# Four-branch sequence mixer: two attentions, S5, HGRN, gated output, layer norm

A Trainium2 kernel in Tile, and a series of changes to it. Each change is traced through the code, then its result is given.

The kernel projects a 512 x 1024 input through fourteen 256-column weight groups, splitting inputs and weights into a float32r value and a float32r residual so that three matmuls per chunk approach fp32 accuracy. The string `ORDER` interleaves the projections with two generators, `s5_gen` and `hgrn_gen`, then runs attention per 128-row tile, the gates, the output projection and a layer norm. Weights arrive by DMA in raw tiles of 2 KiB per partition, GpSimd writes the rounded copy h, a subtraction writes the residual l, and the tensor engine accumulates in PSUM, which the scalar and vector engines empty. Tiles share slots by tag (`raw`, `wh`, `wl`, `big`, `qkt`, `vtt`, `gtt`), and a slot passes on when all accessors of its tile are done. Semaphores are generated from tracked tile accesses, while the DMA queue of the sync engine keeps the order of the code.

## The inputs

The reference program's inputs, by name, type and shape:

~~~text
x: float32 [1, 512, 1024]
w_in: float32 [1, 1024, 3584]
rel_bias: float32 [32, 8]
s5_a_re: float32 [1, 16, 64]
s5_a_im: float32 [1, 16, 64]
s5_log_dt: float32 [1, 16]
s5_b_re: float32 [1, 16, 64, 16]
s5_b_im: float32 [1, 16, 64, 16]
s5_c_re: float32 [1, 16, 16, 64]
s5_c_im: float32 [1, 16, 16, 64]
s5_d: float32 [1, 256]
s5_glu_w: float32 [1, 256, 256]
s5_glu_b: float32 [1, 256]
hgrn_lower: float32 [1, 256]
branch_gain: float32 [1, 1024]
w_out: float32 [1, 1024, 1024]
ln_g: float32 [1, 1024]
ln_b: float32 [1, 1024]
~~~

## The kernel

This version passes the check below.

~~~python
import math
from contextlib import ExitStack
import numpy as np
import concourse.bass as bass
import concourse.tile as tile
from concourse import mybir
from concourse.masks import make_identity
from concourse._compat import with_exitstack
F32 = mybir.dt.float32
F32R = mybir.dt.float32r
I32 = mybir.dt.int32
BF16 = mybir.dt.bfloat16
AF = mybir.ActivationFunctionType
OP = mybir.AluOpType
PSUM = bass.MemoryType.PSUM
S = 512
D = 1024
NK = 8
W = 256
ALPHA = 2.0 ** 0.25
BIG = 1e30
RMS_EPS = 1e-6
LN_EPS = 1e-5
NBIG = 14
NR = 4
NL = 5
NW = 5
ORDER = ("us B R C qc S S S ic H H H S S qa H kd ka va G S H S H qd S vd "
         "H L A1 A2 A0 A3 g0 g1 g2 g3 W P0 P1 O0 P2 O1 P3 O2 O3")
WO = [("big", "big")] + [("qkt", "qkt")] * 5 + [("vtt", "vtt")] + [("wh", "wl")]
BUFS = {"wh": NW, "wl": NL, "big": NBIG, "qkt": 12, "vtt": 2}
WARM = 8
HP = 4000
GROUPS = ["fc", "us", "qc", "ic", "ka", "qa", "kd", "qd", "va", "vd", "g0", "g1", "g2", "g3"]
@with_exitstack
def build(ctx: ExitStack, tc: tile.TileContext, xT, xN, w_in, w_out, ln_g, ln_b,
          relc, consts, s5bc, out):
    nc = tc.nc
    V, A, G, T, Q = nc.vector, nc.scalar, nc.gpsimd, nc.tensor, nc.sync
    cp = ctx.enter_context(tc.tile_pool(name="cp", bufs=1))
    wp = ctx.enter_context(tc.tile_pool(name="wp", bufs=NW))
    xp = ctx.enter_context(tc.tile_pool(name="xp", bufs=8))
    bp = ctx.enter_context(tc.tile_pool(name="bp", bufs=NBIG))
    sp = ctx.enter_context(tc.tile_pool(name="sp", bufs=2))
    ap = ctx.enter_context(tc.tile_pool(name="ap", bufs=3))
    dp = ctx.enter_context(tc.tile_pool(name="dp", bufs=1, space=bass.MemoryType.DRAM))
    pp = ctx.enter_context(tc.tile_pool(name="pp", bufs=2, space=PSUM))
    def big(shape, nm, dt=F32):
        return bp.tile(shape, dt, tag="big", name=nm)
    def ps(nm, tag, shape=(128, 512)):
        return pp.tile(list(shape), F32, tag=tag, name=nm)
    ctx.enter_context(tc.manual_schedule(engines={mybir.EngineType.SP}))
    xh, xl = [], []
    xraw = [big([128, 2, S], f"xr{kk}") for kk in range(4)]
    def load_x(k):
        kk, u = k // 2, k % 2
        raw = xraw[kk]
        if u == 0:
            xh.append(xp.tile([128, 2, S], F32R, tag="xs", name=f"xh{kk}"))
            xl.append(xp.tile([128, 2, S], F32R, tag="xs", name=f"xl{kk}"))
        h, l = xh[kk], xl[kk]
        Q.dma_start(raw[:, u], xT[:, k, :])
        A.activation(h[:, u], raw[:, u], AF.Copy)
        V.tensor_tensor(l[:, u], raw[:, u], h[:, u].bitcast(F32), OP.subtract)
    def load_w(g):
        ws = []
        with tc.high_priority(offset=HP - 200 if g else 0):
            for q in range(4):
                raw = wp.tile([128, 2, W], F32, tag="raw", name=f"wr{g}_{q}", bufs=NR)
                Q.dma_start(raw, w_in[g, :, 2 * q:2 * q + 2])
                h = wp.tile([128, 2, W], F32R, tag="wh", name=f"wh{g}_{q}", bufs=NW)
                l = wp.tile([128, 2, W], F32R, tag="wl", name=f"wl{g}_{q}", bufs=NL)
                G.tensor_scalar(h, raw, 1.0, 0.0, OP.mult, OP.add)
                V.tensor_tensor(l, raw, h.bitcast(F32), OP.subtract)
                ws.append((h, l))
        return ws
    def xs(lst, k, a=0, b=S):
        return lst[k // 2][:, k % 2, a:b]
    def proj_cm(name, evac, ws=None, k_outer=False, tag="pj"):
        g = GROUPS.index(name)
        if ws is None:
            ws = load_w(g)
        po = [None, None]
        order = [(k, ct) for k in range(NK) for ct in range(2)] if k_outer else \
                [(k, ct) for ct in range(2) for k in range(NK)]
        for k, ct in order:
            if k == 0:
                po[ct] = ps(f"pj_{name}{ct}", tag)
            wh, wl = ws[k // 2]
            c = slice(ct * 128, ct * 128 + 128)
            T.matmul(po[ct], wh[:, k % 2, c], xs(xh, k), start=(k == 0), stop=False)
            T.matmul(po[ct], wh[:, k % 2, c], xs(xl, k), start=False, stop=False)
            T.matmul(po[ct], wl[:, k % 2, c], xs(xh, k), start=False, stop=(k == NK - 1))
            if k == NK - 1:
                with tc.high_priority(offset=HP):
                    evac(ct, po[ct])
    def proj_tm(name, evac):
        g = GROUPS.index(name)
        ws = load_w(g)
        for tp in range(2):
            po = ps(f"pj_{name}{tp}", "pj", (128, 2, W))
            for t2 in range(2):
                a = (2 * tp + t2) * 128
                for k in range(NK):
                    wh, wl = ws[k // 2]
                    T.matmul(po[:, t2], xs(xh, k, a, a + 128), wh[:, k % 2], start=(k == 0), stop=False)
                    T.matmul(po[:, t2], xs(xh, k, a, a + 128), wl[:, k % 2], start=False, stop=False)
                    T.matmul(po[:, t2], xs(xl, k, a, a + 128), wh[:, k % 2], start=False, stop=(k == NK - 1))
            with tc.high_priority(offset=HP):
                evac(tp, po)
    with tc.high_priority(offset=HP + 200):
        wz = big([128, 512], "wz", BF16)
        V.memset(wz, 0.0)
        pw_ = ps("warm", "sm")
        for i in range(WARM):
            T.matmul(pw_, wz[:, 0:128], wz, start=(i == 0), stop=(i == WARM - 1))
    ws_0 = []
    with tc.high_priority(offset=HP):
        cst = cp.tile([128, 44], F32, name="cst")
        for k in range(NK):
            load_x(k)
            if k == 1:
                Q.dma_start(cst, consts[:, 0:44])
            if k % 2 == 0:
                w0 = [wp.tile([128, 2, W], dt, tag=tg, name=f"{tg}0_{k // 2}", bufs=nb)
                      for dt, tg, nb in ((F32, "raw", NR), (F32R, "wh", NW), (F32R, "wl", NL))]
                ws_0.append((w0[1], w0[2]))
            raw, h, l = (t[:, k % 2] for t in w0)
            Q.dma_start(raw, w_in[0, :, k])
            G.tensor_scalar(h, raw, 1.0, 0.0, OP.mult, OP.add)
            V.tensor_tensor(l, raw, h.bitcast(F32), OP.subtract)
    ident = cp.tile([128, 128], F32, name="ident")
    make_identity(nc, ident)
    relct = bp.tile([34, 648], F32, tag="qkt", name="relct", bufs=12)
    relt = relct[:, 640:648]
    s5t, d5, glb, low, gn = (cst[:, a:b] for a, b in ((0, 24), (24, 32), (32, 34), (34, 36), (36, 44)))
    cst2 = cp.tile([128, 288], F32, name="cst2")
    msk = cst2.bitcast(I32).rearrange("p (l c) -> p l c", l=3)
    glw = big([128, 2, W], "glw")
    bc = bp.tile([128, 4, 8, 32], F32, tag="vtt", name="bc", bufs=2)
    loads = {"B": lambda: Q.dma_start(bc, s5bc.rearrange("p (a j c) -> p a j c", a=4, j=8)),
             "R": lambda: (Q.dma_start(relct, relc), bias_scr()),
             "C": lambda: Q.dma_start(cst2, consts[:, 556:844]),
             "G": lambda: Q.dma_start(glw, consts[:, 44:556].rearrange("p (k c) -> p k c", k=2))}
    lbt = cp.tile([128, 6], F32, name="lbt")
    G.tensor_tensor(lbt[:, 0:2], low, low, OP.subtract)
    A.activation(lbt[:, 2:4], lbt[:, 0:2], AF.Exp)
    rc = cp.tile([128, 2], F32, name="rc")
    V.reciprocal(rc, lbt[:, 2:4])
    G.tensor_tensor(lbt[:, 2:4], lbt[:, 2:4], rc, OP.mult)
    G.tensor_tensor(lbt[:, 4:6], lbt[:, 2:4], lbt[:, 2:4], OP.subtract)
    oml = cp.tile([128, 2], F32, name="oml")
    G.tensor_scalar(oml, lbt[:, 4:6], -1.0, 1.0, OP.mult, OP.add)
    lb = lbt[:, 4:6]
    TB = [big([128, 2, S], f"TB{i}") for i in range(4)]
    NCP = 64
    scr = dp.tile([8, NCP, 640], F32, name="scr")
    def bias_scr():
        bsb = bp.tile([8, 640], F32, tag="qkt", name="bsb", bufs=12)
        for a, n in ((0, 512), (512, 128)):
            pb = ps(f"pb{a}", "sm")
            T.matmul(pb[0:8, 0:n], relt, relct[:, a:a + n], start=True, stop=True)
            V.tensor_copy(bsb[:, a:a + n], pb[0:8, 0:n])
        A.dma_start(scr, bsb.unsqueeze(1).to_broadcast([8, NCP, 640]))
    def load_tb():
        for i in range(4):
            for ph in range(128 // NCP):
                src = bass.AP(scr.tensor, 127 - NCP * ph + 2 * i * NCP * 640, [[639, NCP], [NCP * 640, 2], [1, 512]])
                Q.dma_start(TB[i][NCP * ph:NCP * ph + NCP], src)
    def tmp(shape, tag, nm):
        return ap.tile(shape, F32, tag=tag, name=nm)
    def quad(nm):
        t = [tmp([128, 2, 8, 32], "nl", f"{nm}{i}") for i in range(2)]
        return [t[i // 2][:, i % 2] for i in range(4)]
    def cmul(eng, o_r, o_i, ar, ai, br, bi, shape, nm):
        t = quad(nm) if len(shape) == 3 else \
            [sp.tile(list(shape), F32, tag=f"cm_{i}", name=f"{nm}{i}", bufs=1) for i in range(4)]
        eng.tensor_tensor(t[0], ar, br, OP.mult)
        eng.tensor_tensor(t[1], ai, bi, OP.mult)
        eng.tensor_tensor(t[2], ar, bi, OP.mult)
        eng.tensor_tensor(t[3], ai, br, OP.mult)
        eng.tensor_tensor(o_r, t[0], t[1], OP.subtract)
        eng.tensor_tensor(o_i, t[2], t[3], OP.add)
    MAGIC = 12582912.0
    def exp_small(o, x, kf, r, nm):
        LO = -87.3
        V.tensor_scalar(r, x, LO, 88.0, OP.max, OP.min)
        V.tensor_scalar(kf, r, 1.0 / math.log(2.0), MAGIC, OP.mult, OP.add)
        V.tensor_scalar(kf, kf, MAGIC, None, OP.subtract)
        V.scalar_tensor_tensor(r, kf, -0.693359375, r, OP.mult, OP.add)
        V.scalar_tensor_tensor(r, kf, 0.693359375 - math.log(2.0), r, OP.mult, OP.add)
        V.tensor_scalar(o, r, 1.0 / 5040, None, OP.mult)
        for c in (1.0 / 720, 1.0 / 120, 1.0 / 24, 1.0 / 6, 0.5, 1.0):
            V.scalar_tensor_tensor(o, o, c, r, OP.add, OP.mult)
        V.tensor_scalar(o, o, 1.0, None, OP.add)
        ki = cp.tile([128, 8], I32, name=f"ki{nm}")
        V.tensor_scalar(ki, kf, 127.0, None, OP.add)
        V.tensor_scalar(ki, ki, 23, None, OP.logical_shift_left)
        V.tensor_tensor(o, o, ki.bitcast(F32), OP.mult)
        V.scalar_tensor_tensor(o, x, LO, o, OP.is_ge, OP.mult)
    y = [big([128, 4, W], f"y{i}") for i in range(4)]
    U4 = big([128, 8, 128], "U4")
    def evac_us(ct, po):
        pv = po.rearrange("p (n s) -> p s n", s=4)
        for s in range(4):
            for q in range(4):
                o, i_ = U4[32 * s:32 * s + 32, 4 * ct + q], pv[32 * q:32 * q + 32, s]
                A.activation(o, i_, AF.Copy)
    def s5_gen():
        t = cp.tile([128, 56, 8], F32, name="s5s")
        cnt = [0]
        def sl():
            cnt[0] += 1
            return t[:, cnt[0] - 1]
        ar, ai, ld = s5t[:, 0:8], s5t[:, 8:16], s5t[:, 16:24]
        dt = sl()
        exp_small(dt, ld, sl(), sl(), "a")
        da = sl()
        V.tensor_tensor(da, dt, ar, OP.mult)
        mag = sl()
        exp_small(mag, da, sl(), sl(), "b")
        th = sl()
        V.tensor_tensor(th, dt, ai, OP.mult)
        kf = sl()
        V.tensor_scalar(kf, th, 1.0 / (2 * math.pi), MAGIC, OP.mult, OP.add)
        V.tensor_scalar(kf, kf, MAGIC, None, OP.subtract)
        c1 = 6.28125
        c2 = 0.0019350051879882812
        c3 = 2 * math.pi - c1 - c2
        r = th
        for c in (c1, c2, c3):
            V.scalar_tensor_tensor(r, kf, -c, r, OP.mult, OP.add)
        V.tensor_scalar(r, r, 3.1415925, -3.1415925, OP.min, OP.max)
        sn, hf, cs = sl(), sl(), sl()
        A.activation(sn, r, AF.Sin)
        A.activation(hf, r, AF.Sin, scale=0.5)
        V.tensor_tensor(hf, hf, hf, OP.mult)
        V.tensor_scalar(cs, hf, -2.0, 1.0, OP.mult, OP.add)
        m2, m4 = sl(), sl()
        pw = {}
        a_r, a_i = sl(), sl()
        V.tensor_tensor(a_r, mag, cs, OP.mult)
        V.tensor_tensor(a_i, mag, sn, OP.mult)
        pw[1] = (a_r, a_i)
        for n, (p, q) in {2: (1, 1), 3: (2, 1), 4: (2, 2)}.items():
            pw[n] = (sl(), sl())
            cmul(V, pw[n][0], pw[n][1], pw[p][0], pw[p][1], pw[q][0], pw[q][1], (128, 8), f"pw{n}_")
        V.tensor_tensor(m2, mag, mag, OP.mult)
        V.tensor_tensor(m4, m2, m2, OP.mult)
        e2 = (sl(), sl())
        e4 = (sl(), sl())
        cmul(V, e2[0], e2[1], cs, sn, cs, sn, (128, 8), "e2_")
        cmul(V, e4[0], e4[1], e2[0], e2[1], e2[0], e2[1], (128, 8), "e4_")
        nr, den, t1, t2, zr, zi = sl(), sl(), sl(), sl(), sl(), sl()
        V.tensor_scalar(nr, a_r, 1.0, -1.0, OP.mult, OP.add)
        V.tensor_tensor(t1, ar, ar, OP.mult)
        V.tensor_tensor(t2, ai, ai, OP.mult)
        V.tensor_tensor(den, t1, t2, OP.add)
        V.reciprocal(den, den)
        V.tensor_tensor(t1, nr, ar, OP.mult)
        V.tensor_tensor(t2, a_i, ai, OP.mult)
        V.tensor_tensor(zr, t1, t2, OP.add)
        V.tensor_tensor(zr, zr, den, OP.mult)
        V.tensor_tensor(t1, a_i, ar, OP.mult)
        V.tensor_tensor(t2, nr, ai, OP.mult)
        V.tensor_tensor(zi, t1, t2, OP.subtract)
        V.tensor_tensor(zi, zi, den, OP.mult)
        wv_r, wv_i = big([128, 8, 4, 32], "wv_r"), big([128, 8, 4, 32], "wv_i")
        def bcst(v):
            return v.unsqueeze(2).to_broadcast([128, 8, 32])
        cmul(V, wv_r[:, :, 3], wv_i[:, :, 3], bcst(zr), bcst(zi), bc[:, 0], bc[:, 1], (128, 8, 32), "bb")
        for s in (2, 1, 0):
            pr, pi = pw[3 - s]
            cmul(V, wv_r[:, :, s], wv_i[:, :, s], bcst(pr), bcst(pi), wv_r[:, :, 3], wv_i[:, :, 3],
                 (128, 8, 32), f"wv{s}")
        cwr, cwi = big([128, 8, 4, 32], "cwr"), big([128, 8, 4, 32], "cwi")
        nci = bc[:, 3]
        V.tensor_scalar(nci, nci, -1.0, None, OP.mult)
        yield
        wt_r, wt_i = big([128, 8, 128], "wt_r"), big([128, 8, 128], "wt_i")
        for wv, wtt, nm in ((wv_r, wt_r, "r"), (wv_i, wt_i, "i")):
            for hf_ in range(2):
                pt = ps(f"wvt{nm}{hf_}", "sm", (128, 4, 128))
                for j in range(4):
                    T.transpose(pt[:, j], wv[:, hf_ * 4 + j].rearrange("p s c -> p (s c)"), ident)
                A.activation(wtt[:, hf_ * 4:hf_ * 4 + 4], pt, AF.Copy)
        fir = big([128, 8, 4, 32], "fir")
        G.memset(fir, 0.0)
        pk = ps("pk", "sm", (128, 2, 128))
        for hf in range(2):
            for ri, (wv, cc) in enumerate(((wv_r, bc[:, 2]), (wv_i, nci))):
                for jj in range(4):
                    T.matmul(pk[32 * jj:32 * jj + 32, hf], cc[:, 4 * hf + jj],
                             wv[:, 4 * hf + jj].rearrange("p s c -> p (s c)"), start=(ri == 0), stop=(ri == 1),
                             tile_position=(0, 32 * jj))
        kk_ = tmp([128, 2, 128], "nl", "kk_")
        A.activation(kk_, pk, AF.Copy)
        pk2 = ps("pk2", "sm", (128, 2, 4, 32))
        for hf in range(2):
            T.transpose(pk2[:, hf].rearrange("p a c -> p (a c)"), kk_[:, hf], ident)
        A.activation(fir[:, :, 3], pk2.rearrange("p h a c -> p (h a) c"), AF.Copy)
        dd = tmp([128, 8, 32], "nl", "dd")
        V.tensor_tensor(dd[96:128], ident[96:128, 96:128].unsqueeze(1).to_broadcast([32, 8, 32]),
                        d5[96:128].unsqueeze(2).to_broadcast([32, 8, 32]), OP.mult)
        V.tensor_tensor(fir[96:128, :, 3], fir[96:128, :, 3], dd[96:128], OP.add)
        for t_ in (2, 1, 0):
            for s in range(t_ + 1):
                src = 3 - t_ + s
                A.activation(fir[32 * s:32 * s + 32, :, t_], fir[32 * src:32 * src + 32, :, 3], AF.Copy)
        yield
        tr, ti = big([128, 8, 128], "tr"), big([128, 8, 128], "ti")
        V.memset(tr[:, :, 0:1], 1.0)
        V.memset(ti[:, :, 0:1], 0.0)
        er, ei = e4
        m = 1
        while m < 128:
            br = er.unsqueeze(2).to_broadcast([128, 8, m])
            bi = ei.unsqueeze(2).to_broadcast([128, 8, m])
            t4 = [tmp([128, 8, 64], "nl", f"tb{m}_{i}")[:, :, 0:m] for i in range(2)]
            x_r, x_i = tr[:, :, 0:m], ti[:, :, 0:m]
            o_r, o_i = tr[:, :, m:2 * m], ti[:, :, m:2 * m]
            V.tensor_tensor(o_r, x_r, br, OP.mult)
            V.tensor_tensor(t4[0], x_i, bi, OP.mult)
            V.tensor_tensor(o_i, x_r, bi, OP.mult)
            V.tensor_tensor(t4[1], x_i, br, OP.mult)
            V.tensor_tensor(o_r, o_r, t4[0], OP.subtract)
            V.tensor_tensor(o_i, o_i, t4[1], OP.add)
            if 2 * m < 128:
                n_r, n_i = sl(), sl()
                cmul(V, n_r, n_i, er, ei, er, ei, (128, 8), f"em{m}_")
                er, ei = n_r, n_i
            m *= 2
        yield
        z_r, z_i = big([128, 8, 128], "z_r"), big([128, 8, 128], "z_i")
        ta, tb = big([128, 8, 128], "s5ta"), big([128, 8, 128], "s5tb")
        for hf in range(2):
            js = slice(4 * hf, 4 * hf + 4)
            pr, pi = ps(f"vr{hf}", "sm", (128, 4, 128)), ps(f"vi{hf}", "sm", (128, 4, 128))
            for j in range(4):
                T.matmul(pr[:, j], wt_r[:, 4 * hf + j], U4[:, 4 * hf + j], start=True, stop=True)
                T.matmul(pi[:, j], wt_i[:, 4 * hf + j], U4[:, 4 * hf + j], start=True, stop=True)
            V.tensor_tensor(z_r[:, js], pr, tr[:, js], OP.mult)
            V.tensor_tensor(z_i[:, js], pr, ti[:, js], OP.mult)
            V.tensor_tensor(ta[:, js], pi, ti[:, js], OP.mult)
            V.tensor_tensor(tb[:, js], pi, tr[:, js], OP.mult)
            V.tensor_tensor(z_r[:, js], z_r[:, js], ta[:, js], OP.add)
            V.tensor_tensor(z_i[:, js], tb[:, js], z_i[:, js], OP.subtract)
            for j in range(4 * hf, 4 * hf + 4):
                for z in (z_r, z_i):
                    V.tensor_tensor_scan(z[:, j], m4[:, j:j + 1].to_broadcast([128, 128]), z[:, j], 0.0,
                                         OP.mult, OP.add)
            V.tensor_tensor(ta[:, js], z_r[:, js], ti[:, js], OP.mult)
            V.tensor_tensor(tb[:, js], z_i[:, js], ti[:, js], OP.mult)
            V.tensor_tensor(z_r[:, js], z_r[:, js], tr[:, js], OP.mult)
            V.tensor_tensor(z_i[:, js], z_i[:, js], tr[:, js], OP.mult)
            V.tensor_tensor(z_r[:, js], z_r[:, js], tb[:, js], OP.subtract)
            V.tensor_tensor(z_i[:, js], z_i[:, js], ta[:, js], OP.add)
            yield
        for t_ in range(4):
            pr, pi = pw[t_ + 1]
            tt = quad(f"cw{t_}")
            V.tensor_tensor(tt[0], bcst(pr), bc[:, 2], OP.mult)
            V.tensor_tensor(tt[1], bcst(pi), nci, OP.mult)
            V.tensor_tensor(tt[2], bcst(pr), nci, OP.mult)
            V.tensor_tensor(tt[3], bcst(pi), bc[:, 2], OP.mult)
            V.tensor_tensor(cwr[:, :, t_], tt[0], tt[1], OP.add)
            V.tensor_tensor(cwi[:, :, t_], tt[2], tt[3], OP.subtract)
        yield
        gT = big([128, 2, 4, 128], "gT")
        for hf in range(2):
            po = ps(f"y4{hf}", "sm", (128, 4, 128))
            for jj in range(4):
                j = 4 * hf + jj
                f2 = "p t c -> p (t c)"
                T.matmul(po[:, jj], fir[:, j].rearrange(f2), U4[:, j], start=True, stop=False)
                T.matmul(po[:, jj, 1:], cwr[:, j].rearrange(f2), z_r[:, j, 0:127], start=False, stop=False)
                T.matmul(po[:, jj, 1:], cwi[:, j].rearrange(f2), z_i[:, j, 0:127], start=False, stop=True)
            for s in range(4):
                for q in range(4):
                    A.activation(gT[32 * q:32 * q + 32, hf, s], po[32 * s:32 * s + 32, q], AF.Gelu_apprx_tanh)
        gw = big([128, 2, 2, W], "gw", F32R)
        A.activation(gw[:, 0], glw, AF.Copy)
        V.tensor_tensor(gw[:, 1], glw, gw[:, 0].bitcast(F32), OP.subtract)
        gh, gl = (big([128, 2, 4, 128], n_, F32R) for n_ in ("gh", "gl"))
        for k in range(2):
            A.activation(gh[:, k], gT[:, k], AF.Copy)
            V.tensor_tensor(gl[:, k], gT[:, k], gh[:, k].bitcast(F32), OP.subtract)
        yield
        yb = ta.rearrange("p (a m) s -> p a (m s)", a=2).rearrange("p a (n s) -> p a n s", s=4)
        sg = tb.rearrange("p (a s) n -> p a s n", a=2)
        for ct in range(2):
            po = ps(f"glu{ct}", "sm", (128, 4, 128))
            for k in range(2):
                cs = slice(ct * 128, ct * 128 + 128)
                T.matmul(po, gw[:, 0, k, cs], gh[:, k], start=(k == 0), stop=False)
                T.matmul(po, gw[:, 1, k, cs], gh[:, k], start=False, stop=False)
                T.matmul(po, gw[:, 0, k, cs], gl[:, k], start=False, stop=(k == 1))
            A.activation(sg[:, ct], po, AF.Sigmoid, bias=glb[:, ct:ct + 1])
            V.tensor_tensor(yb[:, ct].rearrange("p n s -> p s n"), sg[:, ct], gT[:, ct], OP.mult)
        for tp in range(2):
            pt = ps(f"ybt{tp}", "sm", (128, 2, 2, 128))
            for t2 in range(2):
                for ct in range(2):
                    a = (2 * tp + t2) * 32
                    T.transpose(pt[:, t2, ct], yb[:, ct, a:a + 32].rearrange("p n s -> p (n s)"), ident)
            for t2 in range(2):
                A.activation(y[2 * tp + t2][:, 2], pt[:, t2].rearrange("p b c -> p (b c)"), AF.Copy)
        yield
    fc = big([128, 2, S], "fc")
    kc = big([128, 2, S], "kc")
    qc = big([128, 2, S], "qc")
    ic = big([128, 4, W], "ic")
    def evac_fc(ct, po):
        A.activation(fc[:, ct], po, AF.Sigmoid)
        V.tensor_scalar(fc[:, ct], fc[:, ct], oml[:, ct:ct + 1], lb[:, ct:ct + 1], OP.mult, OP.add)
        V.tensor_scalar(kc[:, ct], fc[:, ct], -1.0, 1.0, OP.mult, OP.add)
    def evac_qc(ct, po):
        A.activation(qc[:, ct], po, AF.Silu)
    def evac_ic(tp, po):
        A.activation(ic[:, 2 * tp:2 * tp + 2], po, AF.Copy)
    def hgrn_gen():
        st = [big([128, 2, 4, 64], f"st{h}") for h in range(2)]
        qbt = bp.tile([128, 2, 1792], F32, tag="gtt", name="qbt", bufs=1)
        def scores(nm, shape, col):
            pss = {}
            for a in range(2):
                for h in range(2):
                    pss[h, a] = ps(f"hs{nm}_{h}{a}", ("sc", "pt")[h], (128, 4, shape))
            for a in range(2):
                for c2 in range(4):
                    for h, cpar in ((0, 0), (1, 1), (0, 1), (1, 0)):
                        c = 2 * c2 + cpar
                        rh = slice(64 * h, 64 * h + 64)
                        o, r = col(pss[h, a][64 * cpar:64 * cpar + 64, c2], rh, a, c)
                        T.matmul(o, kc[rh, a, 64 * c:64 * c + 64], r, start=True, stop=True)
            return pss
        pss = scores("d", 64, lambda o, rh, a, c: (o, qc[rh, a, 64 * c:64 * c + 64]))
        for h in range(2):
            for a in range(2):
                for q in range(2):
                    sl = slice(64 * q, 64 * q + 64)
                    V.tensor_tensor(st[h][sl, a], pss[h, a][sl],
                                    ident[sl, sl].unsqueeze(1).to_broadcast([64, 4, 64]), OP.mult)
        yield
        qb = [qbt[:, i] for i in range(2)]
        def view(i, m):
            return qb[i].rearrange("p (x s m) -> p x s m", s=7, m=m)
        q4 = qc.rearrange("p a (x j) -> p (a x) j", j=4)
        f4 = fc.rearrange("p a (x j) -> p (a x) j", j=4)
        v = view(0, 1)[:, :, :, 0]
        V.tensor_tensor(v[:, :, 0:2], q4[:, :, 0:2], f4[:, :, 0:2], OP.mult)
        V.tensor_tensor(v[:, :, 4:7:2], q4[:, :, 2:4], f4[:, :, 2:4], OP.mult)
        tot = fc.rearrange("p a t -> p (a t)")
        for li, m in enumerate((1, 4, 16)):
            X = 256 // m
            v = view(li % 2, m)
            tv = tot.rearrange("p (x j) -> p x j", j=4)
            bq = [128, X, m]
            V.tensor_tensor(v[:, :, 5], v[:, :, 6], tv[:, :, 2:3].to_broadcast(bq), OP.mult)
            V.tensor_tensor(v[:, :, 2:4].rearrange("p x s m -> p x (s m)"), v[:, :, 4:6].rearrange("p x s m -> p x (s m)"),
                            tv[:, :, 1:2].to_broadcast([128, X, 2 * m]), OP.mult)
            nn = 16 // m
            def col(o, rh, a, c):
                x0 = (a * 8 + c) * nn
                return (o.rearrange("p (n s) -> p n s", n=nn),
                        v[rh, x0:x0 + nn, 1:7].rearrange("p n s m -> p n (s m)"))
            pss = scores(str(li), 96, col)
            sf = tmp([128, X, 2], "pT", f"sf{m}")
            nt = tmp([128, X], "pT", f"tot{m}")
            V.tensor_tensor(sf[:, :, 1], tv[:, :, 2], tv[:, :, 3], OP.mult)
            V.tensor_tensor(sf[:, :, 0], tv[:, :, 1], sf[:, :, 1], OP.mult)
            V.tensor_tensor(nt, tv[:, :, 0], sf[:, :, 0], OP.mult)
            if li < 2:
                w = view(1 - li % 2, 4 * m)
                src = v.rearrange("p (x j) s m -> p x j s m", j=4)
                t0 = tv.rearrange("p (x i) j -> p x i j", i=4)
                for jj, sl in ((0, slice(0, 2)), (2, slice(4, 7, 2))):
                    A.activation(w[:, :, sl, 0:m], src[:, :, jj:jj + 2, 0], AF.Copy)
                    V.tensor_tensor(w[:, :, sl, m:4 * m], src[:, :, jj:jj + 2, 1:4].rearrange("p x j s m -> p x j (s m)"),
                                    t0[:, :, jj:jj + 2, 0:1].to_broadcast([128, X // 4, 2, 3 * m]), OP.mult)
            else:
                w = qc.rearrange("p a (c t) -> p (a c) t", t=64)
                A.activation(w[:, :, 0:m], v[:, :, 0], AF.Copy)
                V.tensor_tensor(w[:, :, m:], v[:, :, 1:4].rearrange("p x s m -> p x (s m)"),
                                tv[:, :, 0:1].to_broadcast([128, X, 3 * m]), OP.mult)
            kv = kc.rearrange("p a (x j m) -> p (a x) j m", j=4, m=m)
            V.tensor_tensor(kv[:, :, 0:2], kv[:, :, 0:2], sf.unsqueeze(3).to_broadcast([128, X, 2, m]), OP.mult)
            V.tensor_tensor(kv[:, :, 2], kv[:, :, 2], tv[:, :, 3:4].to_broadcast(bq), OP.mult)
            for h in range(2):
                for a in range(2):
                    dst = st[h][:, a].rearrange("p c (n s) -> p c n s", n=nn)
                    src = pss[h, a].rearrange("p c (n s) -> p c n s", n=nn)
                    for d0, s0, n_, o_ in ((m, 0, 3, 0), (2 * m, 3 * m, 2, 48), (3 * m, 5 * m, 1, 80)):
                        mm = msk[:, li, o_:o_ + 16 * n_].rearrange("p (n s) -> p n s", n=nn)
                        V.copy_predicated(dst[:, :, :, d0:4 * m], mm.unsqueeze(1).to_broadcast([128, 4, nn, n_ * m]),
                                          src[:, :, :, s0:s0 + n_ * m])
            tot = nt
            yield
        tot = tot.rearrange("p (a c) -> p a c", a=2)
        kt = fc.rearrange("p a (c t) -> p a c t", c=4)
        for a in range(2):
            pt = ps(f"kt{a}", "pt", (128, 4, 128))
            for t4 in range(4):
                T.transpose(pt[:, t4], kc[:, a, 128 * t4:128 * t4 + 128], ident)
            A.activation(kt[:, a], pt, AF.Copy)
        yield
        hs = [None] * 8
        hst = [big([128, 4, 2, 128], f"hst{i}") for i in range(2)]
        for c2 in range(4):
            pu = [ps(f"pu{c2}_{q}", ("sc", "pt")[q], (128, 2, 128)) for q in range(2)]
            for a in range(2):
                for q in range(2):
                    if 2 * c2 + q == 7:
                        continue
                    T.matmul(pu[q][:, a], kt[64 * q:64 * q + 64, a, c2],
                             ic[64 * q:64 * q + 64, c2, 128 * a:128 * a + 128], start=True, stop=True)
            for q in range(2):
                c = 2 * c2 + q
                if c == 7:
                    continue
                h_ = hst[c // 4][:, c % 4]
                if c == 0:
                    V.tensor_copy(h_, pu[q])
                else:
                    for a in range(2):
                        V.scalar_tensor_tensor(h_[:, a], hs[c - 1][:, a], tot[:, a, c:c + 1], pu[q][:, a],
                                               OP.mult, OP.add)
                hs[c] = h_
        yield
        for t_ in hst:
            G.memset(t_[0:64, :, :, 64:128], 0.0)
            G.memset(t_[64:128, :, :, 0:64], 0.0)
        for tp in range(2):
            po = ps(f"ho{tp}", "sm", (128, 2, W))
            for t2 in range(2):
                c2 = 2 * tp + t2
                for a in range(2):
                    for q in range(2):
                        c = 2 * c2 + q
                        rq = slice(64 * q, 64 * q + 64)
                        ca = slice(128 * a, 128 * a + 128)
                        if c:
                            T.matmul(po[rq, t2, ca], qc[:, a, 64 * c:64 * c + 64], hs[c - 1][:, a],
                                     start=True, stop=False)
                    for h in range(2):
                        for q in range(2):
                            c = 2 * c2 + q
                            rq = slice(64 * q, 64 * q + 64)
                            col = slice(128 * a + 64 * h, 128 * a + 64 * h + 64)
                            T.matmul(po[rq, t2, col], st[h][rq, a, c2], ic[rq, c2, col],
                                     start=(c == 0), stop=(c == 0 or h == 1))
            for t2 in range(2):
                A.activation(y[2 * tp + t2][:, 3], po[:, t2], AF.Copy, scale=0.125)
        yield
    qt = {n: [bp.tile([128, 2, S], F32R, tag="qkt", name=f"{n}{a}", bufs=12) for a in range(2)]
          for n in ("qa", "ka", "qd", "kd")}
    kl = {n: [bp.tile([128, 2, S], F32R, tag="qkt", name=f"{n}l{a}", bufs=12) for a in range(2)] for n in ("ka", "kd")}
    ROWS = (slice(0, 64), slice(64, 128))
    vt = {n: bp.tile([128, 4, W], F32, tag="vtt", name=n, bufs=2) for n in ("va", "vd")}
    gta = bp.tile([128, 4, 4, W], F32, tag="gtt", name="gta", bufs=1)
    gt = [gta[:, i] for i in range(4)]
    def evac_q(n):
        def f(ct, po):
            t = qt[n][ct]
            for h in range(2):
                A.activation(t[ROWS[h], h], po[ROWS[h]], AF.Copy, scale=-0.125)
            for h in range(2):
                r, o = ROWS[h], ROWS[1 - h]
                V.scalar_tensor_tensor(t[o, h], po[r], -0.125, t[r, h].bitcast(F32), OP.mult, OP.subtract)
        return f
    def evac_k(n):
        def f(ct, po):
            t = qt[n][ct]
            for h in range(2):
                r, o = ROWS[h], ROWS[1 - h]
                A.activation(t[r, h], po[r], AF.Copy)
                A.activation(t[o, h], po[r], AF.Copy)
            for h in range(2):
                r, o = ROWS[h], ROWS[1 - h]
                G.memset(kl[n][ct][o, h].bitcast(F32), 0.0)
                V.tensor_tensor(kl[n][ct][r, h], po[r], t[r, h].bitcast(F32), OP.subtract)
        return f
    def evac_v(n):
        def f(tp, po):
            A.activation(vt[n][:, 2 * tp:2 * tp + 2], po, AF.Copy)
        return f
    def evac_g(i):
        def f(tp, po):
            A.activation(gt[i][:, 2 * tp:2 * tp + 2], po, AF.Copy)
        return f
    woh, wol = [], []
    def load_wo():
        for k in range(NK):
            hl = []
            for t_, n_ in zip(WO[k], ("woh", "wol")):
                if t_ in ("wh", "wl"):
                    hl.append([wp.tile([128, 512], F32R, tag=t_, name=f"{n_}{k}_{hf}", bufs=BUFS[t_]) for hf in range(2)])
                else:
                    t = bp.tile([128, D], F32R, tag=t_, name=f"{n_}{k}", bufs=BUFS[t_])
                    hl.append([t[:, 0:512], t[:, 512:1024]])
            for hf in range(2):
                raw = wp.tile([128, 512], F32, tag="raw", name=f"wor{k}_{hf}", bufs=NR)
                Q.dma_start(raw, w_out[:, k, 512 * hf:512 * hf + 512])
                h, l = hl[0][hf], hl[1][hf]
                G.tensor_scalar(h, raw, gn[:, k:k + 1], 0.0, OP.mult, OP.add)
                V.scalar_tensor_tensor(l, raw, gn[:, k:k + 1], h.bitcast(F32), OP.mult, OP.subtract)
            woh.append(hl[0])
            wol.append(hl[1])
    lng = big([128, D], "lng")
    lnb = big([128, D], "lnb")
    mhalf = cp.tile([128, 16], F32, name="mhalf")
    G.memset(mhalf, -0.5)
    last_exp = [None]
    def attn_tile(i, y, ssum):
        n = (i + 1) * 128
        for br in range(2):
            q_, k_, v_ = (("qa", "ka", "va"), ("qd", "kd", "vd"))[br]
            oT = [None, None]
            for a in range(2):
                pts = []
                for h in range(2):
                    hd = 4 * br + 2 * a + h
                    sc = ps(f"sc{i}_{hd}", "sc")
                    qs = slice(128 * i, 128 * i + 128)
                    T.matmul(sc[:, 0:n], qt[q_][a][:, h, qs], qt[k_][a][:, h, 0:n], start=True, stop=False)
                    T.matmul(sc[:, 0:n], qt[q_][a][:, h, qs], kl[k_][a][:, h, 0:n], start=False, stop=True)
                    nl = ap.tile([128, S], F32, tag="nl", name=f"nl{i}_{hd}")
                    nm = ap.tile([128, 1], F32, tag="nm", name=f"nm{i}_{hd}")
                    V.tensor_tensor_reduce(nl[:, 0:n], sc[:, 0:n], TB[hd // 2][:, hd % 2, (3 - i) * 128:512], 1.0, 3e38,
                                           OP.add, OP.min, nm)
                    last_exp[0] = A.activation(nl[:, 0:n], nl[:, 0:n], AF.Exp, bias=nm, scale=-1.0,
                                               accum_out=ssum[:, hd:hd + 1]).ins
                    pt = ps(f"pt{i}_{hd}", "pt", (128, 4, 128))
                    for kt in range(i + 1):
                        T.transpose(pt[:, kt], nl[:, 128 * kt:128 * kt + 128], ident)
                    p_ = ap.tile([128, 4, 128], F32, tag="pT", name=f"pT{i}_{hd}")
                    (V.tensor_copy if hd % 2 else (lambda o, x: A.activation(o, x, AF.Copy)))(
                        p_[:, 0:i + 1], pt[:, 0:i + 1])
                    pts.append(p_)
                po = ps(f"po{i}_{br}{a}", "sm")
                for kt in range(i + 1):
                    for h in range(2):
                        c = 128 * a + 64 * h
                        T.matmul(po[64 * h:64 * h + 64, 0:128], vt[v_][:, kt, c:c + 64], pts[h][:, kt],
                                 start=(kt == 0), stop=(kt == i))
                ot = ap.tile([128, 128], F32, tag="ot", name=f"ot{i}_{br}{a}")
                A.activation(ot, po[:, 0:128], AF.Copy)
                oT[a] = ot
            pt = ps(f"oT{i}_{br}", "sm", (128, 2, 128))
            for a in range(2):
                T.transpose(pt[:, a], oT[a], ident)
            A.activation(y[:, br], pt.rearrange("p a c -> p (a c)"), AF.Copy)
    ms_all = cp.tile([128, 4, 16], F32, name="ms_all")
    rs_all = cp.tile([128, 4, 16], F32, name="rs_all")
    def norm_tile(i, y, ssum):
        yg = y.rearrange("p b (g c) -> p (b g) c", c=64)
        sq = big([128, 16, 64], f"sq{i}")
        A.activation(sq, yg, AF.Square)
        V.tensor_reduce(ms_all[:, i], sq, mybir.AxisListType.X, OP.add)
        s2 = ap.tile([128, 16], F32, tag="s2", name=f"s2{i}")
        V.scalar_tensor_tensor(s2, ssum, RMS_EPS, ssum, OP.mult, OP.mult)
        V.scalar_tensor_tensor(ms_all[:, i], ms_all[:, i], 1.0 / 64, s2, OP.mult, OP.add)
    def rsqrt(o, x, n, nm):
        t = cp.tile([128, n], F32, name=f"rq{nm}")
        oi = o.bitcast(I32)
        V.tensor_scalar(oi, x.bitcast(I32), 1, None, OP.logical_shift_right)
        V.tensor_scalar(oi, oi, -1.0, float(0x5f3759df), OP.mult, OP.add)
        for _ in range(3):
            V.tensor_tensor(t, o, o, OP.mult)
            V.tensor_tensor(t, t, x, OP.mult)
            V.tensor_scalar(t, t, -0.5, 1.5, OP.mult, OP.add)
            V.tensor_tensor(o, o, t, OP.mult)
    def scale_tile(i, y):
        yg = y.rearrange("p b (g c) -> p (b g) c", c=64)
        V.tensor_tensor(yg, yg, rs_all[:, i].unsqueeze(2).to_broadcast([128, 16, 64]), OP.mult)
    yhs, yls, xrs = {}, {}, {}
    def prep_tile(i, y):
        xr = xrs[i] = big([128, D], f"xn{i}")
        Q.dma_start(xr, xN[128 * i:128 * i + 128])
        if i == 0:
            Q.dma_start(lng, ln_g.to_broadcast([128, D]))
            Q.dma_start(lnb, ln_b.to_broadcast([128, D]))
        for b in range(4):
            with tc.issue_after(last_exp[0]):
                A.activation(gt[b][:, i], gt[b][:, i], AF.Silu)
            V.tensor_tensor(y[:, b], y[:, b], gt[b][:, i], OP.mult)
        yf = y.rearrange("p b c -> p (b c)")
        yh, yl = (big([128, NK, 128], f"{n_}{i}", F32R) for n_ in ("yh", "yl"))
        yhs[i], yls[i] = yh, yl
        for b in range(4):
            pt = ps(f"yt{i}_{b}", ("pt", "sm")[b % 2], (128, 2, 128))
            for k in range(2):
                kk = 2 * b + k
                T.transpose(pt[:, k], yf[:, 128 * kk:128 * kk + 128], ident)
            A.activation(yh[:, 2 * b:2 * b + 2], pt, AF.Copy)
            V.tensor_tensor(yl[:, 2 * b:2 * b + 2], pt, yh[:, 2 * b:2 * b + 2].bitcast(F32), OP.subtract)
    def out_tile(i):
        yh, yl = yhs[i], yls[i]
        xr = xrs[i]
        cols = ((0, 512), (512, 512)) if i < 3 else ((0, 512), (512, 256), (768, 256))
        st = ap.tile([128, 3, 6], F32, tag="bst", name=f"bst{i}")
        for n_, (c0, w_) in enumerate(cols):
            cs = slice(c0, c0 + w_)
            po = ps(f"out{i}_{n_}", ("pj", "sc")[(i + n_) % 2] if n_ < 2 else "sm")[:, 0:w_]
            for k in range(NK):
                wh, wl = (w[k][c0 // 512][:, c0 % 512:c0 % 512 + w_] for w in (woh, wol))
                T.matmul(po, yh[:, k], wh, start=(k == 0), stop=False)
                T.matmul(po, yh[:, k], wl, start=False, stop=False)
                T.matmul(po, yl[:, k], wh, start=False, stop=(k == NK - 1))
            V.scalar_tensor_tensor(xr[:, cs], xr[:, cs], ALPHA, po, OP.mult, OP.add)
            V.bn_stats(st[:, n_], xr[:, cs])
        mv = ap.tile([128, 2], F32, tag="mv", name=f"mv{i}")
        V.bn_aggr(mv, st[:, 0:len(cols)])
        rs = ap.tile([128, 2], F32, tag="rs", name=f"rs{i}")
        G.tensor_scalar(rs[:, 0:1], mv[:, 1:2], 1.0, LN_EPS, OP.mult, OP.add)
        G.tensor_tensor(rs[:, 0:1], rs[:, 0:1], mhalf[:, 0:1], OP.pow)
        for hf in range(2):
            cs = slice(512 * hf, 512 * hf + 512)
            V.scalar_tensor_tensor(xr[:, cs], xr[:, cs], mv[:, 0:1], lng[:, cs], OP.subtract, OP.mult)
            V.scalar_tensor_tensor(xr[:, cs], xr[:, cs], rs[:, 0:1], lnb[:, cs], OP.mult, OP.add)
            Q.dma_start(out[128 * i:128 * i + 128, cs], xr[:, cs])
    sg_, hg_ = s5_gen(), hgrn_gen()
    projs = {"us": (proj_cm, evac_us), "qc": (proj_cm, evac_qc), "ic": (proj_tm, evac_ic),
             "ka": (proj_cm, evac_k("ka")), "qa": (proj_cm, evac_q("qa")),
             "kd": (proj_cm, evac_k("kd")), "qd": (proj_cm, evac_q("qd")),
             "va": (proj_tm, evac_v("va")), "vd": (proj_tm, evac_v("vd"))}
    proj_cm("fc", evac_fc, ws_0, True, "sc")
    def attn(i):
        ssum = ap.tile([128, 16], F32, tag="ss", name=f"ss{i}", bufs=4)
        G.memset(ssum, 1.0)
        attn_tile(i, y[i], ssum)
        norm_tile(i, y[i], ssum)
        rsqrt(rs_all[:, i], ms_all[:, i], 16, f"a{i}")
        scale_tile(i, y[i])
    for tok in ORDER.split():
        if tok == "S":
            next(sg_)
        elif tok == "H":
            next(hg_)
        elif tok in loads:
            loads[tok]()
        elif tok == "L":
            for g_ in (sg_, hg_):
                assert next(g_, None) is None
            load_tb()
        elif tok[0] == "g":
            proj_tm(tok, evac_g(int(tok[1])))
        elif tok == "W":
            load_wo()
        elif tok[0] == "A":
            attn(int(tok[1]))
        elif tok[0] == "P":
            prep_tile(int(tok[1]), y[int(tok[1])])
        elif tok[0] == "O":
            out_tile(int(tok[1]))
        else:
            f, ev = projs[tok]
            f(tok, ev)
def _layouts(x, w_in, rel_bias, s5_a_re, s5_a_im, s5_log_dt, s5_b_re, s5_b_im, s5_c_re, s5_c_im,
             s5_d, s5_glu_w, s5_glu_b, hgrn_lower, branch_gain, w_out, ln_g, ln_b):
    c = np.ascontiguousarray
    x0 = np.asarray(x)[0]
    d = {}
    d["xT"] = c(x0.T.reshape(NK, 128, S).transpose(1, 0, 2))
    d["xN"] = c(x0)
    w = np.asarray(w_in)[0]
    slot = {n: i for i, n in enumerate(["qa", "ka", "va", "us", "qc", "fc", "ic", "qd", "kd", "vd"])}
    order = [0, 3, 1, 2]
    for i, b in enumerate(order):
        slot[f"g{i}"] = 10 + b
    w = w.reshape(NK, 128, 14, W)[:, :, [slot[g] for g in GROUPS]]
    d["w_in"] = c(w.transpose(2, 1, 0, 3))
    perm = np.concatenate([np.arange(W) + W * b for b in order])
    d["w_out"] = c(np.asarray(w_out)[0][perm].reshape(NK, 128, D).transpose(1, 0, 2))
    gain = np.asarray(branch_gain)[0][perm].reshape(NK, 128).T
    d["ln_g"] = c(np.asarray(ln_g))
    d["ln_b"] = c(np.asarray(ln_b))
    relc = np.zeros((34, 648), np.float32)
    rel = relc[:, 640:]
    rel[:32] = np.asarray(rel_bias)
    rel[32, 0:4] = 1.0
    rel[33, 4:8] = 1.0
    dist = 511 - np.arange(639)
    dpos = np.maximum(dist, 0)
    large = 16 + (np.log(np.maximum(dpos, 1).astype(np.float32) / np.float32(16))
                  / np.float32(math.log(2048 / 16)) * np.float32(16)).astype(np.int32)
    bucket = np.where(dpos < 16, dpos, np.minimum(large, 31))
    relc[bucket, np.arange(639)] = -1.0
    relc[32, :639] = np.where(dist < 0, BIG, 0.0)
    mult = np.zeros(639)
    for win, dil in ((128, 1), (512, 4), (2048, 16)):
        mult += (dist >= 0) & (dist % dil == 0) & (dist <= win)
    relc[33, :639] = np.where(mult > 0, -np.log(np.maximum(mult, 1)), BIG)
    d["relc"] = relc
    def gp(a):
        return np.asarray(a)[0].reshape(8, 2, 64).transpose(1, 2, 0).reshape(128, 8)
    def blk(a):
        o = np.zeros((2, 64, 8, 2, 16), np.float32)
        a = np.asarray(a).reshape(8, 2, 64, 16)
        for g in range(2):
            o[g, :, :, g] = a[:, g].transpose(1, 0, 2)
        return o.reshape(128, 256)
    ld = np.repeat(np.asarray(s5_log_dt)[0].reshape(8, 2).T[:, None], 64, axis=1).reshape(128, 8)
    d["s5bc"] = c(np.concatenate([
        blk(np.asarray(s5_b_re)[0]), blk(np.asarray(s5_b_im)[0]),
        blk(np.asarray(s5_c_re)[0].transpose(0, 2, 1)), blk(np.asarray(s5_c_im)[0].transpose(0, 2, 1))], axis=1))
    mk = np.zeros((128, 3, 96), np.int32)
    s_ = np.arange(128) % 64
    for li in range(3):
        m = 4 ** li
        o_ = 0
        for jk in range(3):
            t_ = np.array([t for t in range(64) if (t // m) % 4 > jk])
            mk[:, li, o_:o_ + len(t_)] = (s_[:, None] // (4 * m) == t_[None] // (4 * m)) & ((s_[:, None] // m) % 4 == jk)
            o_ += len(t_)
    d["consts"] = c(np.concatenate([
        gp(s5_a_re), gp(s5_a_im), ld, np.tile(np.asarray(s5_d)[0].reshape(8, 32).T, (4, 1)),
        np.asarray(s5_glu_b)[0].reshape(2, 128).T, np.asarray(hgrn_lower)[0].reshape(2, 128).T, gain,
        np.asarray(s5_glu_w)[0].reshape(2, 128, W).transpose(1, 0, 2).reshape(128, 2 * W),
        mk.reshape(128, 288).view(np.float32)], axis=1))
    return d
_INS = ["xT", "xN", "w_in", "w_out", "ln_g", "ln_b", "relc", "consts", "s5bc"]
def kernel(**inputs):
    import concourse.bacc as _bacc
    from concourse.bass_utils import run_bass_kernel_spmd as _run
    lay = _layouts(**inputs)
    nc = _bacc.Bacc("TRN2", target_bir_lowering=False, num_devices=1)
    arrays, args = {}, []
    for name in _INS:
        a = lay[name]
        arrays[f"in_{name}_dram"] = a
        args.append(nc.dram_tensor(f"in_{name}_dram", a.shape, mybir.dt.from_np(a.dtype), kind="ExternalInput").ap())
    o = nc.dram_tensor("out_0_dram", (S, D), F32, kind="ExternalOutput").ap()
    with tile.TileContext(nc, schedule_with_timeline_sim=True) as tc:
        build(tc, *args, o)
    r = _run(nc, [arrays], core_ids=[0])
    return np.asarray(r.results[0]["out_0_dram"]).reshape(1, S, D)
~~~

## The check

Each version is built for the chip and then run in the instruction-level simulator with its race detector on. The run must end, and the outputs must be finite and agree with the reference within bounds. A version can fail by a data race (a PSUM bank conflict among them), a semaphore race, a deadlock, NaN or inf, wrong values, a read of memory that it has not written, or a refusal by the build. The simulator fills memory that was never written with NaN and refuses most reads of bytes that still belong to an earlier tile. Tile gives a tile its slot at its first write; tiles of one tag take their slots in the order in which the code first writes them, while other ready work may be reordered; a deadlock over slots is found when the kernel is built.

## Change 1, to the kernel above

~~~diff
--- before.py
+++ after.py
@@ -22,13 +22,13 @@
 RMS_EPS = 1e-6
 LN_EPS = 1e-5
 NBIG = 14
-NR = 4
-NL = 5
-NW = 5
+NR = 6
+NL = 6
+NW = 6
 ORDER = ("us B R C qc S S S ic H H H S S qa H kd ka va G S H S H qd S vd "
          "H L A1 A2 A0 A3 g0 g1 g2 g3 W P0 P1 O0 P2 O1 P3 O2 O3")
 WO = [("big", "big")] + [("qkt", "qkt")] * 5 + [("vtt", "vtt")] + [("wh", "wl")]
-BUFS = {"wh": NW, "wl": NL, "big": NBIG, "qkt": 12, "vtt": 2}
+BUFS = {"wh": NW, "wl": NL, "big": NBIG, "qkt": 10, "vtt": 2}
 WARM = 8
 HP = 4000
 GROUPS = ["fc", "us", "qc", "ic", "ka", "qa", "kd", "qd", "va", "vd", "g0", "g1", "g2", "g3"]
@@ -131,7 +131,7 @@
             V.tensor_tensor(l, raw, h.bitcast(F32), OP.subtract)
     ident = cp.tile([128, 128], F32, name="ident")
     make_identity(nc, ident)
-    relct = bp.tile([34, 648], F32, tag="qkt", name="relct", bufs=12)
+    relct = bp.tile([34, 648], F32, tag="qkt", name="relct", bufs=10)
     relt = relct[:, 640:648]
     s5t, d5, glb, low, gn = (cst[:, a:b] for a, b in ((0, 24), (24, 32), (32, 34), (34, 36), (36, 44)))
     cst2 = cp.tile([128, 288], F32, name="cst2")
@@ -156,7 +156,7 @@
     NCP = 64
     scr = dp.tile([8, NCP, 640], F32, name="scr")
     def bias_scr():
-        bsb = bp.tile([8, 640], F32, tag="qkt", name="bsb", bufs=12)
+        bsb = bp.tile([8, 640], F32, tag="qkt", name="bsb", bufs=10)
         for a, n in ((0, 512), (512, 128)):
             pb = ps(f"pb{a}", "sm")
             T.matmul(pb[0:8, 0:n], relt, relct[:, a:a + n], start=True, stop=True)
@@ -552,9 +552,9 @@
             for t2 in range(2):
                 A.activation(y[2 * tp + t2][:, 3], po[:, t2], AF.Copy, scale=0.125)
         yield
-    qt = {n: [bp.tile([128, 2, S], F32R, tag="qkt", name=f"{n}{a}", bufs=12) for a in range(2)]
+    qt = {n: [bp.tile([128, 2, S], F32R, tag="qkt", name=f"{n}{a}", bufs=10) for a in range(2)]
           for n in ("qa", "ka", "qd", "kd")}
-    kl = {n: [bp.tile([128, 2, S], F32R, tag="qkt", name=f"{n}l{a}", bufs=12) for a in range(2)] for n in ("ka", "kd")}
+    kl = {n: bp.tile([128, 2, S], F32R, tag="qkt", name=f"{n}l", bufs=10) for n in ("ka", "kd")}
     ROWS = (slice(0, 64), slice(64, 128))
     vt = {n: bp.tile([128, 4, W], F32, tag="vtt", name=n, bufs=2) for n in ("va", "vd")}
     gta = bp.tile([128, 4, 4, W], F32, tag="gtt", name="gta", bufs=1)
@@ -576,9 +576,8 @@
                 A.activation(t[r, h], po[r], AF.Copy)
                 A.activation(t[o, h], po[r], AF.Copy)
             for h in range(2):
-                r, o = ROWS[h], ROWS[1 - h]
-                G.memset(kl[n][ct][o, h].bitcast(F32), 0.0)
-                V.tensor_tensor(kl[n][ct][r, h], po[r], t[r, h].bitcast(F32), OP.subtract)
+                r = ROWS[h]
+                V.tensor_tensor(kl[n][r, ct], po[r], t[r, h].bitcast(F32), OP.subtract)
         return f
     def evac_v(n):
         def f(tp, po):
@@ -620,10 +619,11 @@
                 pts = []
                 for h in range(2):
                     hd = 4 * br + 2 * a + h
+                    rh = slice(64 * h, 64 * h + 64)
                     sc = ps(f"sc{i}_{hd}", "sc")
                     qs = slice(128 * i, 128 * i + 128)
                     T.matmul(sc[:, 0:n], qt[q_][a][:, h, qs], qt[k_][a][:, h, 0:n], start=True, stop=False)
-                    T.matmul(sc[:, 0:n], qt[q_][a][:, h, qs], kl[k_][a][:, h, 0:n], start=False, stop=True)
+                    T.matmul(sc[:, 0:n], qt[q_][a][rh, h, qs], kl[k_][rh, a, 0:n], start=False, stop=True)
                     nl = ap.tile([128, S], F32, tag="nl", name=f"nl{i}_{hd}")
                     nm = ap.tile([128, 1], F32, tag="nm", name=f"nm{i}_{hd}")
                     V.tensor_tensor_reduce(nl[:, 0:n], sc[:, 0:n], TB[hd // 2][:, hd % 2, (3 - i) * 128:512], 1.0, 3e38,
~~~

The change sets NR, NL and NW to 6, cuts tag qkt to 10 slots, and packs each key's residuals into one kl tile read by a 64-row matmul. Two things are to be checked: whether every qkt tile, from relct to those of load_wo, gets a slot without a circular wait, and whether that matmul pairs each head's qt rows with its own written kl rows.

A qkt slot is 4 KiB per partition. Token R writes `relct` and `bsb`, and its matmuls and `A.dma_start(scr, ...)` are their last readers. Tokens qa, kd, ka and qd then write eight qt and two kl tiles: eight of them bring the count to ten, and the last two can take the slots R gave up. The ten tiles of `load_wo`, with `BUFS` also at 10, stand at W, after A3, the last reader of qt and kl. Every wait for a qkt slot points back in the code, so no circle forms among them. SBUF balances too: qkt gives up 8 KiB and the wp tags take (2+1+1) x 2 KiB.

`evac_q` puts head h's rounded query in `t[ROWS[h], h]`, and `evac_k` writes `kl[n][r, ct]` with `r = ROWS[h]`; two heads and two ct fill the tile. The matmul reads `qt[q_][a][rh, h, qs]` and `kl[k_][rh, a, 0:n]`, where rh equals ROWS[h], so rows match and all are written. The dropped 64 rows were multiplied by zeros. The Trainium skill's TensorE page keeps matmuls in program order, so `start=True` comes first.

Verdict: it passes the check.

Result: the version passed the check.

## Change 2, on top of change 1

~~~diff
--- before.py
+++ after.py
@@ -22,9 +22,9 @@
 RMS_EPS = 1e-6
 LN_EPS = 1e-5
 NBIG = 14
-NR = 6
-NL = 6
-NW = 6
+NR = 4
+NL = 5
+NW = 5
 ORDER = ("us B R C qc S S S ic H H H S S qa H kd ka va G S H S H qd S vd "
          "H L A1 A2 A0 A3 g0 g1 g2 g3 W P0 P1 O0 P2 O1 P3 O2 O3")
 WO = [("big", "big")] + [("qkt", "qkt")] * 5 + [("vtt", "vtt")] + [("wh", "wl")]
@@ -71,7 +71,7 @@
                 h = wp.tile([128, 2, W], F32R, tag="wh", name=f"wh{g}_{q}", bufs=NW)
                 l = wp.tile([128, 2, W], F32R, tag="wl", name=f"wl{g}_{q}", bufs=NL)
                 G.tensor_scalar(h, raw, 1.0, 0.0, OP.mult, OP.add)
-                V.tensor_tensor(l, raw, h.bitcast(F32), OP.subtract)
+                G.tensor_tensor(l, raw, h.bitcast(F32), OP.subtract)
                 ws.append((h, l))
         return ws
     def xs(lst, k, a=0, b=S):
~~~

The change returns NR to 4 and NL and NW to 5, and moves the subtraction that writes l in load_w from the vector engine to GpSimd. Two things are to be checked: whether the raw, wh and wl slots are released in an order that lets every GpSimd write in load_w proceed, and whether the GpSimd subtraction reads the finished h and leaves the same residual in l.

Each group calls for four raw, four wh and four wl tiles of 2 KiB. The only readers of a raw tile of `load_w` are the two GpSimd instructions after its DMA, so four slots turn over freely. The wh and wl tiles stay until the group's matmuls, four against five slots. Those matmuls precede the next `load_w` in the code, and their PSUM banks are emptied by scalar and vector instructions alone. `load_wo` asks for two wh and two wl tiles, after g3. Each of these slot waits therefore points to earlier code, and every GpSimd write in `load_w` can proceed.

`G.tensor_scalar(h, ...)` and `G.tensor_tensor(l, ...)` both span partitions 0 to 127 of SBUF tiles, and the dependency on h is tracked. The Trainium skill's GPSIMD page gives core k the same 16 partitions in every instruction, so each core reads only h that it wrote itself. The operands are still raw and h, GpSimd's ordinary elementwise path computes in fp32 as the vector engine does, and l is still F32R, so the residual is the same.

Verdict: it passes the check.

Result: the version passed the check.

## Change 3, on top of change 1

~~~diff
--- before.py
+++ after.py
@@ -71,7 +71,7 @@
                 h = wp.tile([128, 2, W], F32R, tag="wh", name=f"wh{g}_{q}", bufs=NW)
                 l = wp.tile([128, 2, W], F32R, tag="wl", name=f"wl{g}_{q}", bufs=NL)
                 G.tensor_scalar(h, raw, 1.0, 0.0, OP.mult, OP.add)
-                V.tensor_tensor(l, raw, h.bitcast(F32), OP.subtract)
+                G.tensor_tensor(l, raw, h.bitcast(F32), OP.subtract)
                 ws.append((h, l))
         return ws
     def xs(lst, k, a=0, b=S):
~~~

The change moves the subtraction that writes l in load_w from the vector engine to GpSimd, with NR, NL and NW kept at 6. Two things are to be checked: whether the GpSimd subtraction reads the finished h and yields the same residual in l, and whether GpSimd's waits for raw, wh and wl slots form no cycle with its other work, such as the memsets of fir and hst.

`G.tensor_scalar(h, raw, 1.0, 0.0, OP.mult, OP.add)` writes h, and the next instruction on the same engine reads raw and h. The access to h is tracked as a read after a write. Both instructions cover partitions 0 to 127, and Q7 core k serves partitions 16k to 16k+15 of each, so a core reads only h it produced. The operands are SBUF tiles, the elementwise path computes in fp32, and l keeps type F32R: the residual raw minus h is unchanged.

A group holds four wh and four wl tiles against six slots each, and a raw tile of `load_w` is done after its two GpSimd readers. A wh or wl slot waits for an earlier group's matmuls, which read weights and x; their PSUM banks are emptied by scalar and vector work. Where an evacuation itself waits for a slot, as qd does for those of token R, vd for `bc` and g0 for `qbt`, the last readers are coded earlier. The memsets of `fir` and `hst` wait on earlier code too, and no `load_w` reads either tile. All these waits point backwards, so they form no cycle.

Verdict: it passes the check.

Result: the version passed the check.

## Change 4, on top of change 2

~~~diff
--- before.py
+++ after.py
@@ -71,7 +71,7 @@
                 h = wp.tile([128, 2, W], F32R, tag="wh", name=f"wh{g}_{q}", bufs=NW)
                 l = wp.tile([128, 2, W], F32R, tag="wl", name=f"wl{g}_{q}", bufs=NL)
                 G.tensor_scalar(h, raw, 1.0, 0.0, OP.mult, OP.add)
-                G.tensor_tensor(l, raw, h.bitcast(F32), OP.subtract)
+                V.tensor_tensor(l, raw, h.bitcast(F32), OP.subtract)
                 ws.append((h, l))
         return ws
     def xs(lst, k, a=0, b=S):
~~~

The change moves the subtraction that writes l in load_w from GpSimd back to the vector engine, with NR at 4 and NL and NW at 5. Two things are to be checked: whether the vector engine's subtraction waits for GpSimd's write of h and precedes any reuse of raw, and whether the wh and wl slots free in time for each later group and load_wo without a circular wait.

`G.tensor_scalar(h, raw, ...)` writes h, and `V.tensor_tensor(l, raw, h.bitcast(F32), OP.subtract)` reads it on another engine. The scheduler tracks that read after write and generates the semaphore wait, so the subtraction sees the finished h. The raw tile has two readers, one per engine, and its slot is released only after all its accessors. The next `Q.dma_start(raw, ...)` given that slot waits for both, so raw cannot be overwritten under the subtraction.

A group needs four wh and four wl tiles, and there are five slots of each. The next group's first pair can take the fifth slot; its other three wait for pairs whose last readers are the previous group's matmuls. Those matmuls and their evacuations stand in the code before the next `load_w`, and they read nothing that it writes. The fc pairs are read before the loop over `ORDER` begins. `load_wo` takes two wh and two wl tiles, at k = 7, after g3's matmuls, and no later line asks for either tag. Every wait for a raw, wh or wl slot points to earlier code, so these waits close no circle.

Verdict: it passes the check.

Result: the version passed the check.
